# A change to a kernel

A Trainium2 kernel in raw Bass. Each change is traced through the code before it is run; then its result is given, and at the end why.

## The inputs

From the reference program:

~~~python
D_MODEL = 1024
BATCH = 1
SEQ = 1024
DEPTH = 1
CHUNK = 64
EPS = 1e-6
SSM_HEADS = 16
SSM_HEAD_DIM = 64
SSM_WIDTH = SSM_HEADS * SSM_HEAD_DIM
SSM_GROUPS = 2
D_STATE = 128
SSM_CONV = 4
XBC_WIDTH = SSM_WIDTH + 2 * SSM_GROUPS * D_STATE
ATTN_HEADS = 16
KV_HEADS = 4
HEAD_DIM = 64
ATTN_WIDTH = ATTN_HEADS * HEAD_DIM
KV_WIDTH = KV_HEADS * HEAD_DIM
WINDOW = 128
WINDOW_CHUNKS = WINDOW // CHUNK
ROPE_DIMS = HEAD_DIM // 4
ROPE_THETA = 500000.0
MIX_WIDTH = SSM_WIDTH + ATTN_WIDTH
IN_WIDTH = SSM_WIDTH + XBC_WIDTH + SSM_HEADS + ATTN_WIDTH + 2 * KV_WIDTH
D_FF = 2816
FFN_CONV = 3
kernel_name = 'hymba_ssd_swa_sink_convglu_block'
_drawn_inputs = setup_inputs
def setup_inputs(seed: int = 0) -> dict:
    key = jax.random.key(seed)
    ks = jax.random.split(key, 20)
    f32 = jnp.float32
    x = jax.random.normal(ks[0], (BATCH, SEQ, D_MODEL), f32)
    offset = jax.random.randint(ks[1], (BATCH, 1), 0, 1024) * CHUNK
    positions = (offset + jnp.arange(SEQ)[None, :]).astype(jnp.int32)
    norm_mix = 1.0 + 0.02 * jax.random.normal(ks[2], (DEPTH, D_MODEL), f32)
    w_in = jax.random.normal(ks[3], (DEPTH, D_MODEL, IN_WIDTH), f32) * D_MODEL ** -0.5
    conv_w = jax.random.normal(ks[4], (DEPTH, SSM_CONV, XBC_WIDTH), f32) * SSM_CONV ** -0.5
    conv_b = 0.02 * jax.random.normal(ks[5], (DEPTH, XBC_WIDTH), f32)
    dt0 = jnp.exp(jax.random.uniform(ks[6], (DEPTH, SSM_HEADS), f32, np.log(1e-3), np.log(1e-1)))
    dt_bias = dt0 + jnp.log(-jnp.expm1(-dt0))
    a_log = jnp.log(jax.random.uniform(ks[7], (DEPTH, SSM_HEADS), f32, 1.0, 16.0))
    d_skip = 1.0 + 0.1 * jax.random.normal(ks[8], (DEPTH, SSM_HEADS), f32)
    ssm_norm = 1.0 + 0.02 * jax.random.normal(ks[9], (DEPTH, SSM_WIDTH), f32)
    q_norm = 1.0 + 0.02 * jax.random.normal(ks[10], (DEPTH, HEAD_DIM), f32)
    k_norm = 1.0 + 0.02 * jax.random.normal(ks[11], (DEPTH, HEAD_DIM), f32)
    sinks = 0.5 * jax.random.normal(ks[12], (DEPTH, ATTN_HEADS), f32)
    w_out = jax.random.normal(ks[13], (DEPTH, MIX_WIDTH, D_MODEL), f32) * MIX_WIDTH ** -0.5
    norm_ffn = 1.0 + 0.02 * jax.random.normal(ks[14], (DEPTH, D_MODEL), f32)
    w_ffn_in = jax.random.normal(ks[15], (DEPTH, D_MODEL, 2 * D_FF), f32) * D_MODEL ** -0.5
    ffn_conv_w = jax.random.normal(ks[16], (DEPTH, FFN_CONV, D_FF), f32) * FFN_CONV ** -0.5
    ffn_conv_b = 0.02 * jax.random.normal(ks[17], (DEPTH, D_FF), f32)
    w_ffn_out = jax.random.normal(ks[18], (DEPTH, D_FF, D_MODEL), f32) * D_FF ** -0.5
    return {'x': x, 'positions': positions, 'norm_mix': norm_mix, 'w_in': w_in,
            'conv_w': conv_w, 'conv_b': conv_b, 'dt_bias': dt_bias, 'a_log': a_log,
            'd_skip': d_skip, 'ssm_norm': ssm_norm, 'q_norm': q_norm, 'k_norm': k_norm,
            'sinks': sinks, 'w_out': w_out, 'norm_ffn': norm_ffn, 'w_ffn_in': w_ffn_in,
            'ffn_conv_w': ffn_conv_w, 'ffn_conv_b': ffn_conv_b, 'w_ffn_out': w_ffn_out}
def setup_inputs(seed=0):
    import zlib
    import numpy as np
    out = dict(_drawn_inputs(seed))
    spreads = {}
    factors = {'norm_mix': 2.829,
     'conv_b': 2.997,
     'ssm_norm': 4.523,
     'q_norm': 8.0,
     'k_norm': 8.0,
     'sinks': 8.0,
     'norm_ffn': 4.507,
     'ffn_conv_b': 6.382,
     'd_skip': 40.526}
    for name, (base, spread) in spreads.items():
        noise = np.random.default_rng([zlib.crc32(name.encode()), seed]).standard_normal(out[name].shape)
        drawn = base * np.exp(spread * noise) if base else spread * noise
        out[name] = __import__('jax').numpy.asarray(drawn.astype(out[name].dtype))
    for name, factor in factors.items():
        out[name] = (out[name] * factor).astype(out[name].dtype)
    return out
~~~

## The kernel

This version passes the check below. Parts that the changes do not touch are left out, as marked.

~~~python
from contextlib import ExitStack
import numpy as np
import concourse.bass as bass
from concourse import mybir
F32 = mybir.dt.float32
F32R = mybir.dt.float32r
I32 = mybir.dt.int32
ACT = mybir.ActivationFunctionType
ALU = mybir.AluOpType
AX = mybir.AxisListType
ds = bass.ds
P = 128
L = 1024
D = 1024
NT = L // P
NK = D // P
HALF = 512
EPS = 1e-6
SSM_H, SSM_P, SSM_G, STATE, SSM_CONV = 16, 64, 2, 128, 4
SSM_W = SSM_H * SSM_P
HPG = SSM_H // SSM_G
XBC_W = SSM_W + 2 * SSM_G * STATE
NB_XBC = XBC_W // P
Q_H, KV_H, HD = 16, 4, 64
QK_H = Q_H + KV_H
CHUNK = 64
# ... lines 27 to 35 left out
KV_W = KV_H * HD
# ... lines 37 to 42 left out
GF = 2
NG = NF // GF
PB = 256
BIG = 1e30
PC_MIX, PC_FFN, PC_SSM, PC_CW = 0, NK, 2 * NK, 3 * NK
# ... lines 48 to 52 left out
class Room:
    def __init__(self, nc, ctx, stage):
        self.nc, self.ctx, self.stage, self.sems = nc, ctx, stage, []
    def sb(self, name, shape, dt=F32):
        return self.ctx.enter_context(self.nc.sbuf_tensor(f"{self.stage}_{name}", shape, dt))
    def ps(self, name, shape):
        return self.ctx.enter_context(self.nc.psum_tensor(f"{self.stage}_{name}", shape, F32))
    def sem(self, name):
        self.sems.append(self.nc.alloc_semaphore(f"{self.stage}_{name}"))
        return self.sems[-1]
# ... lines 63 to 65 left out
class Chain:
    def __init__(self, eng, sem, per=0):
        self.eng, self.sem, self.per, self.base, self.n = eng, sem, per, 0, 0
    def turn(self, i):
        self.base, self.n = i * self.per, 0
    def link(self, ins):
        ins.then_inc(self.sem, 1)
        self.n += 1
        self.eng.wait_ge(self.sem, self.base + self.n)
# ... lines 75 to 81 left out
    K = {}
# ... lines 83 to 98 left out
def constants(nc, r, a, K, psT):
# ... lines 100 to 105 left out
    turned, columns = r.sem("const_turned"), r.sem("columns")
# ... lines 107 to 148 left out
    def vector(dve):
        dve.wait_ge(rows_in, 16 * N_ROWS)
        nc.vector.tensor_copy(posf[:, :], posi[:, :]).then_inc(pos_ready, 1)
        dve.wait_ge(turned, 3)
        nc.vector.tensor_copy(pos[:, :], psT[:, 2 * P:2 * P + NT]).then_inc(pos_copied, 1)
        nc.vector.tensor_copy(K["pc1"][:, :], psT[:, 0:PC1]).then_inc(columns, 1)
        nc.vector.tensor_copy(K["pc2"][:, :], psT[:, P:P + PC2]).then_inc(columns, 1)
# ... lines 156 to 186 left out
def norm(nc, r, src, gain, K, x_sb, hT, psT, junk, xn, full):
    ssq, rstd, power = r.sb("ssq", [P, NT]), r.sb("rstd", [P, NT]), r.sb("power", [P, 1])
    x_in = [r.sem(f"x_in{t}") for t in range(NT)]
# ... lines 190 to 196 stand in the diff
            act.wait_ge(x_in[t], 16)
            if t:
                act.wait_ge(squared, t)
            nc.scalar.activation(junk, x_sb[:, t, :], ACT.Square, accum_out=ssq[:, t:t + 1]).then_inc(squared, 1)
        for t in range(3):
            square(t)
# ... lines 203 to 210 stand in the diff
        nc.gpsimd.memset(power[:, :], -0.5).then_inc(set_power, 1)
        pool.wait_ge(set_power, 1)
        for t in range(NT):
            one = slice(t, t + 1)
            pool.wait_ge(squared, t + 1)
# ... lines 216 to 222 stand in the diff
                dve.wait_ge(turned, t - 1)
            nc.vector.tensor_scalar(xn[t % 2], x_sb[:, t, :], rstd[:, t:t + 1], None, ALU.mult).then_inc(scaled, 1)
        def low(t):
            dve.wait_ge(gained, t + 1)
            dve.wait_ge(hi_done, t + 1)
            nc.vector.tensor_tensor(hT["lo"][:, :, t * P:(t + 1) * P], full[t % 2],
                                    hT["hi"][:, :, t * P:(t + 1) * P].bitcast(F32), ALU.subtract).then_inc(lo_done, 1)
# ... lines 230 to 237 stand in the diff
            nc.vector.tensor_tensor(full[t % 2], psT[t % 2], spread(K["pc1"][:, gain:gain + NK], P), ALU.mult).then_inc(gained, 1)
            if t + 2 < NT:
                scale(t + 2)
            if t:
                low(t - 1)
        low(NT - 1)
    def tensor(pe, t):
        pe.wait_ge(scaled, t + 1)
        if t >= 2:
            pe.wait_ge(gained, t - 1)
        for k in range(NK):
            ins = nc.tensor.transpose(psT[t % 2][:, k, :], xn[t % 2][:, k * P:(k + 1) * P], K["ident"][:, :])
        ins.then_inc(turned, 1)
    return {"scalar": scalar, "gpsimd": gpsimd, "vector": vector, "tensor": tensor, "turned": turned, "lo_done": lo_done}
def product(nc, out, w, h, first, last):
    for n, (a, b) in enumerate(PASSES):
        ins = nc.tensor.matmul(out, w[a], h[b], start=first and n == 0, stop=last and n == len(PASSES) - 1)
    return ins
def xbc(nc, r, a, K, hT, xbcT, S, mem, kv):
    w_in = a["w_in"].rearrange("o (k p) c -> p (o k) c", p=P)
    raw, w, ps, ps_dt, ps_sum, dtT = mem["raw_xbc"], mem["w"], mem["ps_xbc"], mem["ps_dt"], mem["ps_sum"], mem["dtT"]
    act_out, ps_dtT = mem["act_out"], mem["ps_t"][0:SSM_H, :, :].rearrange("p (a b) c -> p a (b c)", a=2)
    wdt_raw = r.sb("wdt_raw", [P, NK, SSM_H])
# ... lines 261 to 267 stand in the diff
    t1, t2, t3, t4 = (r.sb(f"t{n}", [P, NT, SSM_H]) for n in range(4))
    ea = r.sb("ea", [P, SSM_H])
    raw_in = [r.sem(f"raw_in{u}") for u in range(2)]
    stored = [r.sem(f"stored{u}") for u in range(2)]
    dt_in, dt_hi, dt_lo = r.sem("dt_in"), r.sem("dt_hi"), r.sem("dt_lo")
    w_hi, w_lo, mm, evac = r.sem("w_hi"), r.sem("w_lo"), r.sem("mm"), r.sem("evac")
    padded, conv_step, conv_done, silu = r.sem("padded"), r.sem("conv_step"), r.sem("conv_done"), r.sem("silu")
    dt_mm, dve_dt, act_dt, da_ready, sums = r.sem("dt_mm"), r.sem("dve_dt"), r.sem("act_dt"), r.sem("da_ready"), r.sem("sums")
    NP_ = NB_XBC // 2
    def sync(sp):
        const["sync"](sp)
        sp.dma_start(wdt_raw[:, :, :], w_in[:, :, DT0:DT0 + SSM_H]).then_inc(dt_in, 16)
        def body(i, first, last):
            for u in range(2):
                b = i * 2 + u
                if not first:
                    sp.wait_ge(w_hi, b - 1)
                    sp.wait_ge(w_lo, b - 1)
                if last and u == 0:
                    kv["sync"](sp, 0)
                sp.dma_start(raw[:, u], w_in[:, :, ds(b * P + XBC0, P)]).then_inc(raw_in[u], 16)
# ... lines 289 to 292 left out
    def scalar(act):
        def split(b, u):
            act.wait_ge(raw_in[u], (b - u) * 8 + 16)
            nc.scalar.activation(w["hi"][:, 1, :, u * P:(u + 1) * P], raw[:, u], ACT.Copy).then_inc(w_hi, 1)
        def body(i, first, last):
            for u in range(2):
# ... lines 299 to 310 left out
                if not first:
                    act.wait_ge(stored[u], i * 16)
                nc.scalar.activation(act_out[:, u], conv[:, :], ACT.Silu).then_inc(silu, 1)
                act.wait_ge(silu, b + 1)
                act.dma_start(xbcT[ds(b * P, P), :], act_out[:, u]).then_inc(stored[u], 16)
# ... lines 316 to 318 left out
        def decays():
            nc.scalar.activation(ea[:, :], K["alog"][:, :], ACT.Exp).then_inc(act_dt, 1)
            act.wait_ge(dve_dt, 2)
            nc.scalar.activation(t2[:, :, :], t2[:, :, :], ACT.Exp, scale=-1.0).then_inc(act_dt, 1)
            act.wait_ge(dve_dt, 3)
            nc.scalar.activation(t4[:, :, :], t3[:, :, :], ACT.Ln).then_inc(act_dt, 1)
        def decay_exps():
            act.wait_ge(dve_dt, 15)
# ... lines 327 to 344 stand in the diff
    def vector(dve):
        c = Chain(dve, conv_step, 2 * SSM_CONV - 2)
        def split(b, u):
            dve.wait_ge(w_hi, b + 1)
            nc.vector.tensor_tensor(w["lo"][:, 1, :, u * P:(u + 1) * P], raw[:, u], w["hi"][:, 1, :, u * P:(u + 1) * P].bitcast(F32), ALU.subtract).then_inc(w_lo, 1)
        def body(i, first, last):
            c.turn(i)
            for u in range(2):
# ... lines 353 to 362 left out
                for j in range(SSM_CONV - 2, -1, -1):
                    ins = nc.vector.scalar_tensor_tensor(conv[:, :], pre[:, j:j + L], tap(j), conv[:, :], ALU.mult, ALU.add)
# ... lines 365 to 373 left out
        def decays():
# ... lines 375 to 389 left out
            nc.vector.tensor_scalar(S["dA"][:, :, :], t1[:, :, :], -1.0, None, ALU.mult).then_inc(da_ready, 1)
        def decay_sums():
# ... lines 392 to 394 left out
            d.link(nc.vector.tensor_copy(t1[:, :, :], acs))
            nc.vector.tensor_scalar(S["nacs"][:, :, :], t1[:, :, :], -1.0, None, ALU.mult)
# ... lines 397 to 410 stand in the diff
        body(0, True, False)
# ... lines 412 to 422 stand in the diff
        def body(i, first, last):
            for u in range(2):
                b = i * 2 + u
                if first and u == 0:
                    continue
                pe.wait_ge(w_lo, b + 1)
                if not first:
                    pe.wait_ge(evac, b - 1)
                project_half(u, 0)
                project_half(u, 1).then_inc(mm, 1)
# ... lines 433 to 441 stand in the diff
            for k in range(NK):
                ins = product(nc, ps_dtT[:, half], {p: wdt[p][:, k, :] for p in w},
                              {p: hT[p][:, k, half * HALF:(half + 1) * HALF] for p in w}, k == 0, k == NK - 1)
        ins.then_inc(dt_mm, 1)
        project_half(0, 1).then_inc(mm, 1)
        pe.wait_ge(dt_copied, 1)
        for t in range(NT):
            ins = nc.tensor.transpose(ps_dt[:, t, :], dtT[:, t * P:(t + 1) * P], K["ident"][0:SSM_H, 0:SSM_H])
        ins.then_inc(dt_turned, 1)
# ... lines 451 to 464 stand in the diff
    NX = SSM_W // P
    HS = 4
    NS = SSM_H // HS
    raw, w, stage, xc, spread_dA, W, off, y, state = (mem[n] for n in ("raw", "w", "stage", "xc", "spread_dA", "W", "off", "y", "state"))
    xt, xdt, xw, xd = mem["x4"]
    bt = r.sb("bt", [P, SSM_G, P])
    ps, ps_x, ps_bc, ps_s, ps_y = (mem[n] for n in ("ps", "ps_x", "ps_bc", "ps_s", "ps_y"))
    raw_in, w_hi, w_lo = r.sem("raw_in"), r.sem("w_hi"), r.sem("w_lo")
    unit_mm, unit_evac = r.sem("unit_mm"), r.sem("unit_evac")
    stored = [r.sem(f"stored{u}") for u in range(2)]
# ... lines 475 to 504 left out
        def body(j, first):
            tile(j, 0, first)
            weights(sp, j * 2 + 2, False, j * PB + Z0)
            tile(j, 1, first)
            weights(sp, j * 2 + 3, False, j * PB + Q0)
# ... lines 510 to 527 left out
    def scalar(act):
        def split(n, u):
            act.wait_ge(unit_mm, (n - 1) * NU)
            split_hi(act, n, u)
# ... lines 532 to 552 left out
        def body(j, first, last):
            tile(j * 2, first)
            split(j * 2 + 3, 1)
            evacuate(j * 2 + 2, 0, ACT.Silu, j * PB, j * 16 + 16)
            tile(j * 2 + 1, False)
            if not last:
                split(j * 2 + 4, 0)
            evacuate(j * 2 + 3, 1, ACT.Copy, j * PB + SSM_W, j * 16 + 16)
# ... lines 561 to 567 left out
        for u in range(2):
            act.wait_ge(stored[u], 16 * (NJ + 1))
    def gpsimd(pool):
        def tile(t, u, first):
            for s in range(NS):
                if not first:
                    pool.wait_ge(decay_mm, t * NS - (NS - 1 - s))
# ... lines 575 to 580 stand in the diff
                pool.wait_ge(off_skip, t)
            nc.gpsimd.tensor_tensor(xdt[:, :, :], xt[:, :, :], scalars("dt", t), ALU.mult).then_inc(xdt_done, 1)
            nc.gpsimd.tensor_tensor(xw[:, :, :], xt[:, :, :], scalars("wend", t), ALU.mult).then_inc(xw_done, 1)
            nc.gpsimd.tensor_tensor(xd[:, :, :], xt[:, :, :], spread(K["dskip"][:, :], SSM_P), ALU.mult).then_inc(xd_done, 1)
# ... lines 585 to 588 left out
            pool.dma_start(y_out[ds(t * P, P), :], y[:, u].rearrange("p h q -> p (h q)")).then_inc(y_stored[u], 16)
        def body(j, first):
            for u in range(2):
                tile(j * 2 + u, u, first and u == 0)
        pool.wait_ge(da_ready, 1)
# ... lines 594 to 596 left out
    def vector(dve):
        def split(n, u):
            dve.wait_ge(unit_mm, (n - 1) * NU)
            split_lo(dve, n, u)
        def before(t, first):
            for s in range(NS):
# ... lines 603 to 605 left out
                for h in range(HS):
                    head = HS * s + h
                    ins = nc.vector.scalar_tensor_tensor(W[:, head, :], decays[s][:, h, :], S["nacs"][:, ds(t, 1), head],
# ... lines 609 to 630 left out
        def body(j, first, last):
            for u in range(2):
                t = j * 2 + u
                before(t, first and u == 0)
                if not (last and u == 1):
                    split(j * 2 + 3 + u, 1 - u)
                after(t, u, first and u == 0, None if first else j * 16)
# ... lines 638 to 644 left out
    def tensor(pe):
        def project(n, u, first=False):
            pe.wait_ge(w_lo, n + 1)
            for t in range(NT):
                m = t // 2
                if t % 2 == 0 and not (first and m < 2):
                    pe.wait_ge(unit_evac, n * NU + m - 1)
                for k in range(NK):
                    ins = product(nc, ps[:, m % 2, t % 2, :], {p: hT[p][:, k, t * P:(t + 1) * P] for p in w},
                                  {p: w[p][:, u, k, :] for p in w}, k == 0, k == NK - 1)
                if t % 2:
                    ins.then_inc(unit_mm, 1)
        def before(t, u, first, xc_full):
# ... lines 658 to 699 left out
        def body(j, first):
            for u in range(2):
                t = j * 2 + u
                before(t, u, first and u == 0, j * 16 + 16)
                project(j * 2 + 2 + u, u)
# ... lines 705 to 710 stand in the diff
            "first": {"sync": first_weights, "scalar": first_hi, "vector": first_lo}}
def scan_stage(nc, a, K, hT, xbcT, S, proj, y_out):
    with ExitStack() as ctx:
        r, rs = Room(nc, ctx, "xbc"), Room(nc, ctx, "scan")
        mem = {"raw": r.sb("raw", [P, NK, PB]), "w": {part: r.sb(f"w_{part}", [P, 2, NK, PB], F32R) for part in ("hi", "lo")}}
        mem["stage"] = r.sb("stage", [P, 2, NT, PB])
        mem["raw_xbc"] = mem["stage"][:, 0].rearrange("p t (a b) -> p (t a b)", b=P).rearrange("p (u k b) -> p u k b", u=2, b=P)
# ... lines 718 to 736 left out
        mem["ps_xbc"] = ps_xbc
        by_head = lambda ap: flat(ap).rearrange("p (h q) -> p h q", q=SSM_P)
        mem["ps_x"] = by_head(ps_xbc[:, 0])
        mem["ps_y"] = by_head(ps_xbc[:, 1])
        mem["ps_dt"] = ps_5[:, 0:P].rearrange("p (t h) -> p t h", h=SSM_H)
        mem["ps_bc"] = ps_5[:, :].rearrange("p (a g l) -> p a g l", a=2, l=P)
        mem["ps_const"], mem["ps_sum"] = ps_6[:, :], ps_6[:, :].rearrange("p (a b) -> p a b", a=2)
# ... lines 744 to 750 stand in the diff
            def _(sp):
                x["sync"](sp)
                sc["sync"](sp)
            @block.scalar
            def _(act):
                x["scalar"](act)
                sc["scalar"](act)
# ... lines 758 to 771 left out
def mix_stage(nc, a, K, proj, y_in, x_new):
# ... lines 773 to 775 left out
    QW, QKW = Q_H * HD, QK_H * HD
    ROWS = 2 * KV_H
    NW = 8
    WB = NM * 2 // NW
    with ExitStack() as ctx:
        r = Room(nc, ctx, "mix")
        with nc.sbuf_tensor("mix_w_raw", [P, NM, D], F32) as w_raw:
# ... lines 783 to 786 left out
        v_own, v_mixed = r.sb("v_own", [P, KV_W]), r.sb("v_mixed", [P, KV_W])
        yz, x_io = r.sb("yz", [P, 2, D]), r.sb("x_io", [P, D])
# ... lines 789 to 803 left out
        w_in = [r.sem(f"w_in{n}") for n in range(NW)]
        w_hi, w_lo = r.sem("w_hi"), r.sem("w_lo")
        qk_in, z_in, y_in_, x_in = r.sem("qk_in"), r.sem("z_in"), r.sem("y_in"), r.sem("x_in")
        v_own_in, v_own2_in, v_before_in = r.sem("v_own_in"), r.sem("v_own2_in"), r.sem("v_before_in")
# ... lines 808 to 810 left out
        qk_step, qk_read, qn_done, kd_done = r.sem("qk_step"), r.sem("qk_read"), r.sem("qn_done"), r.sem("kd_done")
        q_turned, k_turned, qT_done, kT_moved, kT_done = (r.sem(n) for n in ("q_turned", "k_turned", "qT_done", "kT_moved", "kT_done"))
        s_mm, top_step, ntop_done, exp_done = r.sem("s_mm"), r.sem("top_step"), r.sem("ntop_done"), r.sem("exp_done")
        inv_step, prob_done, prob_turned, probT_done, pv_mm = (r.sem(n) for n in ("inv_step", "prob_done", "prob_turned", "probT_done", "pv_mm"))
        at_hi, at_lo = r.sem("at_hi"), r.sem("at_lo")
        gated, y_squared, y_eps, y_rs_ready, y_scaled = (r.sem(n) for n in ("gated", "y_squared", "y_eps", "y_rs_ready", "y_scaled"))
        y_turned, gained, y_hi, y_lo = (r.sem(n) for n in ("y_turned", "gained", "y_hi", "y_lo"))
        out_mm, out_added = r.sem("out_mm"), r.sem("out_added")
        yt, zt = yz[:, 0], yz[:, 1]
        def piece(n):
            half, part = n // (NW // 2), n // (NW // 4) % 2
            row = (1 - part) * NK + n % (NW // 4) * WB
            return slice(row, row + WB), slice(half * HALF, (half + 1) * HALF)
        w_part = lambda which, n: w[which][:, piece(n)[0], piece(n)[1]]
        w_raw_part = lambda n: w_raw[:, piece(n)[0], piece(n)[1]]
        w_out_part = lambda n: w_out[:, piece(n)[0], piece(n)[1]]
# ... lines 827 to 835 stand in the diff
                qk_cols = slice(SSM_W, SSM_W + QKW)
                v_cols = slice(SSM_W + QKW, SSM_W + QKW + KV_W)
                def load_qk(t):
                    sp.dma_start(qk[:, :, :], proj[ds(t * P, P), qk_cols].rearrange("t (h d) -> t h d", d=HD)).then_inc(qk_in, 16)
                def load_yz(t):
                    sp.dma_start(yt, y_in[ds(t * P, P), :]).then_inc(y_in_, 16)
                    sp.dma_start(zt, proj[ds(t * P, P), 0:SSM_W]).then_inc(z_in, 16)
                def store(t):
                    sp.wait_ge(out_added, t * 2 + 2)
                    sp.dma_start(x_new[ds(t * P, P), :], x_io[:, :]).then_inc(x_out, 16)
                    sp.wait_ge(x_out, t * 16 + 16)
                def body(t, stores, loads_qk, loads):
                    if stores:
                        store(t - 2)
                        sp.dma_start(x_io[:, :], x[ds((t - 1) * P, P), :]).then_inc(x_in, 16)
                    if loads:
                        sp.wait_ge(y_turned, t + 1)
                        load_yz(t + 1)
                    if loads_qk:
                        sp.wait_ge(qk_read, t + 2)
                        load_qk(t + 2)
                    if loads:
                        sp.wait_ge(pv_mm, t * 2 + 2)
                        sp.dma_start(v_own[:, :], proj[ds(t * P + P, P), v_cols]).then_inc(v_own_in, 16)
                        sp.dma_start(v_mixed[0:CHUNK, :], proj[ds(t * P + P, CHUNK), v_cols]).then_inc(v_own2_in, 16)
                        sp.dma_start(v_mixed[CHUNK:, :], proj[ds(t * P + CHUNK, CHUNK), v_cols]).then_inc(v_before_in, 16)
                load_qk(0)
                load_yz(0)
                sp.dma_start(v_own[:, :], proj[0:P, v_cols]).then_inc(v_own_in, 16)
                sp.dma_start(v_mixed[0:CHUNK, :], proj[0:CHUNK, v_cols]).then_inc(v_own2_in, 16)
                for n in range(NW):
                    sp.dma_start(w_raw_part(n), w_out_part(n)).then_inc(w_in[n], 16)
                sp.dma_start(x_io[:, :], x[0:P, :]).then_inc(x_in, 16)
                sp.wait_ge(qk_read, 1)
                load_qk(1)
                body(0, False, True, True)
                body(1, False, True, True)
                with sp.Fori(2, NT - 2) as t:
                    body(t, True, True, True)
                body(NT - 2, True, False, True)
                body(NT - 1, True, False, False)
                store(NT - 2)
                sp.dma_start(x_io[:, :], x[(NT - 1) * P:, :]).then_inc(x_in, 16)
                store(NT - 1)
            @block.scalar
            def _(act):
                def split(n):
                    act.wait_ge(w_in[n], 16)
                    nc.scalar.activation(w_part("hi", n), w_raw_part(n), ACT.Copy).then_inc(w_hi, 1)
# ... lines 885 to 899 left out
                def body(t, first, last):
# ... lines 901 to 903 left out
                    nc.scalar.activation(qT[:, :, :, :].rearrange("p u b c -> p b u c"), ps_t[:, :, :].rearrange("p b (u c) -> p b u c", u=2), ACT.Copy).then_inc(qT_done, 1)
                    if not last:
# ... lines 906 to 928 stand in the diff
            @block.gpsimd
            def _(pool):
                def prepare(t):
# ... lines 932 to 937 left out
                    nc.gpsimd.tensor_tensor(yt, yt, zt, ALU.mult).then_inc(gated, 1)
# ... lines 939 to 949 left out
            def _(dve):
# ... lines 951 to 953 left out
                def split(n):
                    dve.wait_ge(w_hi, n + 1)
                    nc.vector.tensor_tensor(w_part("lo", n), w_raw_part(n), w_part("hi", n).bitcast(F32), ALU.subtract).then_inc(w_lo, 1)
# ... lines 957 to 966 left out
                def rotate_qk(t, first):
                    cos, sin = (repeat(K[n][:, ds(t, 1), :].rearrange("p o f -> p (o f)"), QK_H) for n in ("cos", "sin"))
                    x1, x2 = qn[:, :, 0:RH], qn[:, :, RH:ROPE]
                    for n, (src, wave) in enumerate(((x1, cos), (x2, sin), (x2, cos), (x1, sin))):
                        ins = nc.vector.tensor_tensor(rope[:, n], src, wave, ALU.mult)
# ... lines 972 to 994 left out
                def probs(t, u, keys):
# ... lines 996 to 999 left out
                    nc.vector.tensor_tensor(p, p, spread(inv[:, u], keys), ALU.mult).then_inc(prob_done, 1)
                def body(t, first, last):
# ... lines 1002 to 1009 left out
                        sum_qk(t + 1)
# ... lines 1011 to 1029 stand in the diff
                                            mix["hi"][:, NK:, :].bitcast(F32), ALU.subtract).then_inc(at_lo, 1)
                    dve.wait_ge(y_hi, t + 1)
# ... lines 1032 to 1040 stand in the diff
                scale_y(0)
                tiles(dve, body)
                for half in range(2):
                    add_out(NT - 1, half)
            @block.tensor
            def _(pe):
                def project(t, half, part):
                    if half == 0:
                        pe.wait_ge(y_lo if part else at_lo, t + 1)
                    pe.wait_ge(w_lo, (half * 2 + part + 1) * NW // 4)
                    cols = slice(half * HALF, (half + 1) * HALF)
                    for n in range(NK):
                        m = n if part else NK + n
                        ins = product(nc, ps_o[:, half], {p: mix[p][:, m, :] for p in w}, {p: w[p][:, m, cols] for p in w},
                                      n == 0 and not part, n == NK - 1 and part == 1)
                    if part:
                        ins.then_inc(out_mm, 1)
# ... lines 1058 to 1140 left out
def ffn_stage(nc, a, K, hT, x_sb, src, out):
    w_in = a["w_ffn_in"].rearrange("o (k p) c -> p (o k) c", p=P)
    w_down = a["w_ffn_out"].rearrange("o (f p) c -> p (o f) c", p=P)
    LEAD = FFN_CONV - 1
    NPART = 2 * GF
    NOUT = 2 * NT
    with ExitStack() as ctx:
# ... lines 1148 to 1155 left out
        ps_in = r.ps("ps_in", [P, 2, 2, HALF])
        ps_out = r.ps("ps_out", [P, 4, HALF])
        full = r.sb("full", [P, 2, NK, P])
        nm = norm(nc, r, src, PC_FFN, K, x_sb, hT, [ps_out[:, 2 * u:2 * u + 2, :].rearrange("p a (b c) -> p (a b) c", c=P) for u in range(2)],
# ... lines 1160 to 1162 left out
        w_hi, w_lo, down_hi, down_lo = r.sem("w_hi"), r.sem("w_lo"), r.sem("down_hi"), r.sem("down_lo")
        in_mm, evac, conv_step, conv_done, silu = r.sem("in_mm"), r.sem("evac"), r.sem("conv_step"), r.sem("conv_done"), r.sem("silu")
# ... lines 1165 to 1171 left out
        with nc.Block() as block:
            @block.sync
            def _(sp):
                def body(g, first, last):
                    for q in range(NPART):
                        if not (first and q < 2):
                            sp.wait_ge(w_hi, g * NPART + q - 1)
                            sp.wait_ge(w_lo, g * NPART + q - 1)
                        col = g * (GF * P) + (q // 2) * P + (q % 2) * D_FF
                        sp.dma_start(raw[:, q % 2], w_in[:, :, ds(col, P)]).then_inc(raw_in[q % 2], 16)
                        if q == 1:
                            if not first:
                                sp.wait_ge(down_lo, g)
                            else:
                                sp.wait_ge(nm["turned"], NT)
                            sp.dma_start(down_raw[:, :, :], w_down[:, ds(g * GF, GF), :]).then_inc(down_in, 16)
# ... lines 1188 to 1193 left out
            def _(act):
                def split(g, q, first):
                    act.wait_ge(raw_in[q % 2], g * 32 + 16 * (q // 2) + 16)
                    if not first:
                        act.wait_ge(in_mm, (g - 1) * NPART + q + 1)
                    nc.scalar.activation(w["hi"][:, q], raw[:, q % 2], ACT.Copy).then_inc(w_hi, 1)
                def body(g, first, last):
                    for c in range(GF):
# ... lines 1202 to 1204 left out
                        act.wait_ge(in_mm, g * NPART + 2 * c + 1)
# ... lines 1206 to 1209 left out
                        nc.scalar.activation(pre[:, LEAD:], ps_in[:, 0].rearrange("p a b -> p (a b)"), ACT.Copy).then_inc(evac, 1)
# ... lines 1211 to 1217 left out
                        if c == 1 and not last:
                            split(g + 1, 0, False)
                            split(g + 1, 1, False)
                        act.wait_ge(hid_done, g * GF + c + 1)
# ... lines 1222 to 1229 stand in the diff
                nm["gpsimd"](pool)
            @block.vector
            def _(dve):
                cc = Chain(dve, conv_step, GF * (FFN_CONV - 1))
                def split(g, q, first):
                    dve.wait_ge(w_hi, g * NPART + q + 1)
                    nc.vector.tensor_tensor(w["lo"][:, q], raw[:, q % 2], w["hi"][:, q].bitcast(F32), ALU.subtract).then_inc(w_lo, 1)
# ... lines 1237 to 1240 left out
                def body(g, first, last):
                    cc.turn(g)
                    for c in range(GF):
# ... lines 1244 to 1254 left out
                        nc.vector.scalar_tensor_tensor(conv[:, :], pre[:, 0:L], tap(0), conv[:, :], ALU.mult, ALU.add).then_inc(conv_done, 1)
# ... lines 1256 to 1262 left out
                        dve.wait_ge(in_mm, g * NPART + 2 * c + 2)
                        nc.vector.tensor_tensor(conv[:, :], ps_in[:, 1].rearrange("p a b -> p (a b)"), conv[:, :], ALU.mult).then_inc(hid_done, 1)
                        dve.wait_ge(hid_hi, f + 1)
                        nc.vector.tensor_tensor(hid["lo"][:, c], conv[:, :], hid["hi"][:, c].bitcast(F32), ALU.subtract).then_inc(hid_lo, 1)
                    cc.close()
# ... lines 1268 to 1293 stand in the diff
                    pe.wait_ge(down_lo, g + 1)
                    for n in range(NOUT):
                        t, half = n // 2, n % 2
                        if n >= 4:
                            pe.wait_ge(added, g * NOUT + n - 3)
                        elif not first:
                            pe.wait_ge(added, g * NOUT + n - 3)
                        for c in range(GF):
                            ins = product(nc, ps_out[:, n % 4], {p: hid[p][:, c, t * P:(t + 1) * P] for p in w},
                                          {p: down[p][:, c, half * HALF:(half + 1) * HALF] for p in w}, c == 0, c == GF - 1)
# ... lines 1304 to 1310 stand in the diff
    proj = nc.dram_tensor("proj_scratch", [L, SSM_W + QK_H * HD + KV_W], F32, kind="Internal").ap()
    y = nc.dram_tensor("y_scratch", [L, SSM_W], F32, kind="Internal").ap()
    x_new = nc.dram_tensor("x_new_scratch", [L, D], F32, kind="Internal").ap()
    with ExitStack() as ctx:
        keep = Room(nc, ctx, "keep")
        K = constant_tiles(keep)
        with ExitStack() as first:
            r = Room(nc, first, "in")
            S = {n: r.sb(n, [P, NT, SSM_H]) for n in ("dt", "dA", "nacs", "eacs", "cdec", "wend")}
            hT = {part: r.sb(f"hT_{part}", [P, NK, L], F32R) for part in ("hi", "lo")}
            scan_stage(nc, a, K, hT, xbcT, S, proj, y)
        mix_stage(nc, a, K, proj, y, x_new)
        with ExitStack() as second:
            r = Room(nc, second, "up")
            hT = {part: r.sb(f"hT_{part}", [P, NK, L], F32R) for part in ("hi", "lo")}
# ... lines 1326 to 1342 left out
~~~

## The check

Each version is built for the chip and then run in the instruction-level simulator with its race detector on. The run must end, and the outputs must be finite and agree with the reference within bounds. A version can fail by a data race, a semaphore race, a deadlock, NaN or inf, wrong values, a read of memory that it has not written, or a refusal by the build. The simulator fills memory that was never written with NaN and refuses most reads of bytes that still belong to an earlier tile. The race detector takes semaphore waits and drains, with what follows from them, as order. Queue order serves between TensorE's matmuls and transposes, except in the row-tile case below; on another engine it does not order a compute instruction's write after an earlier compute instruction's read, whatever the distance. It also counts as data races, when nothing orders them, two engines on one PSUM bank and 32-partition quadrant, reads included; two matmuls from different row tiles of one tiling mode into one bank and quadrant; and two Pool instructions in which different Q7 cores both read or both write the same 16 partitions, the cores being counted from each operand's start partition. A wait on an engine's compute instruction covers its earlier compute instructions. Most reads of SBUF or PSUM bytes last written under another tensor's name are refused, padding included.

## Change 1, to the kernel above

~~~diff
--- before.py
+++ after.py
@@ -190,7 +190,7 @@
     squared, meaned, rstd_ready = r.sem("squared"), r.sem("meaned"), r.sem("rstd_ready")
     scaled, turned, gained = r.sem("scaled"), r.sem("turned"), r.sem("gained")
     hi_done, lo_done, set_power = r.sem("hi_done"), r.sem("lo_done"), r.sem("set_power")
-    def scalar(act, before_last):
+    def scalar(act, at_half):
         for t in range(NT):
             act.dma_start(x_sb[:, t, :], src[t * P:(t + 1) * P, :]).then_inc(x_in[t], 16)
         def square(t):
@@ -203,8 +203,8 @@
         for t in range(NT):
             if t + 3 < NT:
                 square(t + 3)
-            if t == NT - 1:
-                before_last()
+            if t == NT // 2:
+                at_half()
             act.wait_ge(gained, t + 1)
             nc.scalar.activation(hT["hi"][:, :, t * P:(t + 1) * P], full[t % 2], ACT.Copy).then_inc(hi_done, 1)
     def gpsimd(pool):
@@ -216,7 +216,7 @@
             nc.gpsimd.tensor_scalar(rstd[:, one], ssq[:, one], 1.0 / D, EPS, ALU.mult, ALU.add).then_inc(meaned, 1)
             pool.wait_ge(meaned, t + 1)
             nc.gpsimd.tensor_tensor(rstd[:, one], rstd[:, one], power[:, :], ALU.pow).then_inc(rstd_ready, 1)
-    def vector(dve, before_last):
+    def vector(dve, at_half):
         def scale(t):
             dve.wait_ge(rstd_ready, t + 1)
             if t >= 2:
@@ -230,8 +230,8 @@
         scale(0)
         scale(1)
         for t in range(NT):
-            if t == NT - 1:
-                before_last()
+            if t == NT // 2:
+                at_half()
             dve.wait_ge(turned, t + 1)
             if t >= 2:
                 dve.wait_ge(lo_done, t - 1)
@@ -261,7 +261,7 @@
     wdt = {part: r.sb(f"wdt_{part}", [P, NK, SSM_H], F32R) for part in ("hi", "lo")}
     pre = r.sb("pre", [P, SSM_CONV - 1 + L])
     conv = r.sb("conv", [P, L])
-    dt_copied, dt_turned = r.sem("dt_copied"), r.sem("dt_turned")
+    decays_made, dt_copied, dt_turned = r.sem("decays_made"), r.sem("dt_copied"), r.sem("dt_turned")
     const = constants(nc, r, a, K, mem["ps_const"])
     nm = norm(nc, r, a["x"].rearrange("o t d -> (o t) d"), PC_MIX, K, mem["x_sb"], hT,
               [mem["ps_t"], ps[:, 1].rearrange("p a (b c) -> p (a b) c", c=P)], mem["junk"], [mem["xn"][:, 0], mem["xn"][:, 1]], [mem["full"][:, 0], mem["full"][:, 1]])
@@ -327,18 +327,18 @@
             nc.scalar.activation(S["eacs"][:, :, :], t1[:, :, :], ACT.Exp).then_inc(act_dt, 1)
             nc.scalar.activation(S["cdec"][:, :, :], ps_sum[:, 1, 0:NT * SSM_H].rearrange("p (t h) -> p t h", h=SSM_H), ACT.Exp).then_inc(act_dt, 1)
             nc.scalar.activation(t2[:, :, :], t2[:, :, :], ACT.Exp).then_inc(act_dt, 1)
-        def before_last():
+        def at_half():
             dt_split()
             split(0, 0)
-        nm["scalar"](act, before_last)
+        nm["scalar"](act, at_half)
         split(1, 1)
         const["scalar_waves"](act)
         body(0, True, False)
         decays()
         with act.Fori(1, NP_ - 1) as i:
             body(i, False, False)
+        body(NP_ - 1, False, True)
         decay_exps()
-        body(NP_ - 1, False, True)
     def gpsimd(pool):
         const["gpsimd"](pool)
         nm["gpsimd"](pool)
@@ -397,14 +397,14 @@
             d.link(nc.vector.tensor_tensor(t2[:, :, :], tot, t1[:, :, :], ALU.subtract))
             d.link(nc.vector.memset(t3[:, 0, 0:1], 0.0))
             dve.wait_ge(act_dt, 6)
-            d.link(nc.vector.tensor_tensor(S["wend"][:, :, :], t2[:, :, :], S["dt"][:, :, :], ALU.mult))
-        def before_last():
+            nc.vector.tensor_tensor(S["wend"][:, :, :], t2[:, :, :], S["dt"][:, :, :], ALU.mult).then_inc(decays_made, 1)
+        def at_half():
             dve.wait_ge(dt_hi, 1)
             nc.vector.tensor_tensor(wdt["lo"][:, :, :], wdt_raw[:, :, :], wdt["hi"][:, :, :].bitcast(F32), ALU.subtract).then_inc(dt_lo, 1)
             split(0, 0)
         nc.vector.memset(pre[:, 0:SSM_CONV - 1], 0.0).then_inc(padded, 1)
         const["vector"](dve)
-        nm["vector"](dve, before_last)
+        nm["vector"](dve, at_half)
         split(1, 1)
         const["vector_waves"](dve)
         copy_dt()
@@ -412,11 +412,11 @@
         decays()
         with dve.Fori(1, NP_ - 1) as i:
             body(i, False, False)
+        body(NP_ - 1, False, True)
         decay_sums()
-        body(NP_ - 1, False, True)
     def tensor(pe):
-        def project_half(u, half):
-            for k in range(NK):
+        def project_half(u, half, ks=range(NK)):
+            for k in ks:
                 ins = product(nc, ps[:, u, half], {p: w[p][:, 1, k, u * P:(u + 1) * P] for p in w},
                               {p: hT[p][:, k, half * HALF:(half + 1) * HALF] for p in w}, k == 0, k == NK - 1)
             return ins
@@ -433,9 +433,12 @@
         const["tensor"](pe)
         for t in range(NT):
             nm["tensor"](pe, t)
-        pe.wait_ge(w_lo, 1)
-        pe.wait_ge(nm["lo_done"], NT // 2)
-        project_half(0, 0)
+            if t == NT - 3:
+                pe.wait_ge(w_lo, 1)
+                pe.wait_ge(nm["lo_done"], NT // 2)
+                project_half(0, 0, range(NK // 2))
+            if t == NT - 2:
+                project_half(0, 0, range(NK // 2, NK))
         pe.wait_ge(dt_lo, 1)
         for half in range(2):
             pe.wait_ge(nm["lo_done"], (half + 1) * NT // 2)
@@ -451,14 +454,14 @@
         body(0, True, False)
         with pe.Fori(1, NP_ - 1) as i:
             body(i, False, False)
+        body(NP_ - 1, False, True)
         pe.wait_ge(da_ready, 1)
         dA = S["dA"][:, :, :].rearrange("p t h -> p (t h)")
         nc.tensor.matmul(ps_sum[:, 0, 0:NT * SSM_H], K["tri"][:, :], dA, start=True, stop=True)
         nc.tensor.matmul(ps_sum[:, 1, 0:NT * SSM_H], K["ones"][:, :], dA, start=True, stop=True).then_inc(sums, 1)
-        body(NP_ - 1, False, True)
     return {"sync": sync, "scalar": scalar, "gpsimd": gpsimd, "vector": vector, "tensor": tensor,
-            "stored": stored, "da_ready": da_ready, "mm": mm}
-def scan(nc, r, a, K, hT, xbcT, S, proj, y_out, mem, xbc_stored, xbc_mm, da_ready):
+            "stored": stored, "da_ready": da_ready, "decays_made": decays_made, "mm": mm}
+def scan(nc, r, a, K, hT, xbcT, S, proj, y_out, mem, xbc_stored, xbc_mm, da_ready, decays_made):
     w_in = a["w_in"].rearrange("o (k p) c -> p (o k) c", p=P)
     proj_v = proj.rearrange("(t p) c -> p t c", p=P)
     xbc_v = xbcT.rearrange("(b p) l -> p b l", p=P)
@@ -575,6 +578,8 @@
                 heads = S["dA"][:, ds(t, 1), HS * s:HS * (s + 1)].rearrange("p o h -> p (o h)")
                 nc.gpsimd.tensor_tensor(spread_dA[:, s], repeat(K["tri"][:, :], HS), spread(heads, P), ALU.mult).then_inc(dA_spread, 1)
             pool.wait_ge(x_copied, t + 1)
+            if first:
+                pool.wait_ge(decays_made, 1)
             if not first:
                 pool.wait_ge(y_mm, t)
                 pool.wait_ge(state_mm, t)
@@ -705,6 +710,7 @@
                 after(t, u, first and u == 0)
         project(0, 0, True)
         project(1, 1)
+        pe.wait_ge(decays_made, 1)
         pe.wait_ge(state_faded, 1)
         turns(pe, body)
     return {"sync": sync, "scalar": scalar, "gpsimd": gpsimd, "vector": vector, "tensor": tensor,
@@ -744,7 +750,7 @@
         mem["ps_s"] = ps_6[:, :].rearrange("p (h l) -> p h l", l=P)
         first = {}
         x = xbc(nc, r, a, K, hT, xbcT, S, mem, first)
-        sc = scan(nc, rs, a, K, hT, xbcT, S, proj, y_out, mem, x["stored"], x["mm"], x["da_ready"])
+        sc = scan(nc, rs, a, K, hT, xbcT, S, proj, y_out, mem, x["stored"], x["mm"], x["da_ready"], x["decays_made"])
         first.update(sc["first"])
         with nc.Block() as block:
             @block.sync
@@ -827,9 +833,15 @@
         flat = lambda ap: ap.rearrange("p a b -> p (a b)")
         def tiles(eng, body):
             body(0, True, False)
-            with eng.Fori(1, NT - 1) as t:
+            body(1, False, False)
+            with eng.Fori(2, NT - 1) as t:
                 body(t, False, False)
             body(NT - 1, False, True)
+        PIECES = {(0, "u0"): [0], (0, "u1"): [1], (0, "end"): [2, 3], (1, "begin"): [4], (1, "u0"): [5], (1, "u1"): [6], (1, "late"): [7]}
+        def split_at(t, place, split):
+            if isinstance(t, int):
+                for n in PIECES.get((t, place), []):
+                    split(n)
         with nc.Block() as block:
             @block.sync
             def _(sp):
@@ -906,23 +918,23 @@
                         act.wait_ge(kd_done, t + 1)
                         square_qk(t + 1)
                     keys0 = CHUNK if first else P
+                    split_at(t, "begin", split)
                     exps(t, 0, keys0)
-                    if first:
-                        split(0)
+                    split_at(t, "u0", split)
                     exps(t, 1, P)
                     copy_probT(t, 0, keys0)
+                    split_at(t, "u1", split)
                     if not last:
                         square_y(t + 1)
                     copy_probT(t, 1, P)
+                    split_at(t, "late", split)
                     act.wait_ge(pv_mm, t * 2 + 2)
                     if not first:
                         act.wait_ge(out_mm, t * 2)
                     nc.scalar.activation(mix["hi"][:, NK:, :], ps_a[:, :, :, :].rearrange("p a b c -> p a (b c)"), ACT.Copy).then_inc(at_hi, 1)
                     act.wait_ge(gained, t + 1)
                     nc.scalar.activation(mix["hi"][:, 0:NK, :], full[:, :, :], ACT.Copy).then_inc(y_hi, 1)
-                    if first:
-                        for n in range(1, NW):
-                            split(n)
+                    split_at(t, "end", split)
                 square_qk(0)
                 square_y(0)
                 tiles(act, body)
@@ -1011,19 +1023,21 @@
                     dve.wait_ge(y_turned, t + 1)
                     nc.vector.tensor_tensor(full[:, :, :], ps_t[:, :, :], spread(K["pc1"][:, PC_SSM:PC_SSM + NK], P), ALU.mult).then_inc(gained, 1)
                     keys0 = CHUNK if first else P
+                    split_at(t, "begin", split)
                     tops(t, 0, keys0)
+                    split_at(t, "u0", split)
                     probs(t, 0, keys0)
                     tops(t, 1, P)
                     if not first:
                         add_out(t - 1, 0)
-                    else:
-                        split(0)
                     if not last:
                         scale_qk(t + 1)
                     probs(t, 1, P)
+                    split_at(t, "u1", split)
                     if not last:
                         rotate_qk(t + 1, False)
                         scale_y(t + 1)
+                    split_at(t, "late", split)
                     tc.close(), ic.close()
                     dve.wait_ge(at_hi, t + 1)
                     nc.vector.tensor_tensor(mix["lo"][:, NK:, :], ps_a[:, :, :, :].rearrange("p a b c -> p a (b c)"),
@@ -1032,9 +1046,7 @@
                     nc.vector.tensor_tensor(mix["lo"][:, 0:NK, :], full[:, :, :], mix["hi"][:, 0:NK, :].bitcast(F32), ALU.subtract).then_inc(y_lo, 1)
                     if not first:
                         add_out(t - 1, 1)
-                    else:
-                        for n in range(1, NW):
-                            split(n)
+                    split_at(t, "end", split)
                 sum_qk(0)
                 scale_qk(0)
                 rotate_qk(0, True)
@@ -1222,8 +1234,7 @@
                         if not first:
                             act.wait_ge(out_mm, g * NOUT)
                         nc.scalar.activation(hid["hi"][:, c], conv[:, :], ACT.Copy).then_inc(hid_hi, 1)
-                nm["scalar"](act, lambda: split(0, 0, True))
-                split(0, 1, True)
+                nm["scalar"](act, lambda: (split(0, 0, True), split(0, 1, True)))
                 groups(act, body)
             @block.gpsimd
             def _(pool):
@@ -1268,26 +1279,25 @@
                     for n in range(NOUT):
                         add(g, n)
                 nc.vector.memset(pre[:, 0:LEAD], 0.0).then_inc(padded, 1)
-                nm["vector"](dve, lambda: split(0, 0, True))
-                split(0, 1, True)
+                nm["vector"](dve, lambda: (split(0, 0, True), split(0, 1, True)))
                 groups(dve, body)
             @block.tensor
             def _(pe):
+                def project_half(q, half, ks=range(NK)):
+                    for k in ks:
+                        ins = product(nc, ps_in[:, q % 2, half], {p: w[p][:, q, k, :] for p in w},
+                                      {p: hT[p][:, k, half * HALF:(half + 1) * HALF] for p in w}, k == 0, k == NK - 1)
+                    return ins
                 def project(g, q, first):
                     c, kind = q // 2, q % 2
                     pe.wait_ge(w_lo, g * NPART + q + 1)
                     if not first:
                         pe.wait_ge(hid_done if kind else evac, g * GF + c)
-                    for half in range(2):
-                        if first:
-                            pe.wait_ge(nm["lo_done"], (half + 1) * NT // 2)
-                        for k in range(NK):
-                            ins = product(nc, ps_in[:, kind, half], {p: w[p][:, q, k, :] for p in w},
-                                          {p: hT[p][:, k, half * HALF:(half + 1) * HALF] for p in w}, k == 0, k == NK - 1)
-                    ins.then_inc(in_mm, 1)
+                    project_half(q, 0)
+                    project_half(q, 1).then_inc(in_mm, 1)
                 def body(g, first, last):
-                    for q in range(1, NPART):
-                        project(g, q, first and q == 1)
+                    for q in range(2 if first else 1, NPART):
+                        project(g, q, False)
                     if not last:
                         project(g + 1, 0, False)
                     pe.wait_ge(hid_lo, (g + 1) * GF)
@@ -1304,7 +1314,17 @@
                         ins.then_inc(out_mm, 1)
                 for t in range(NT):
                     nm["tensor"](pe, t)
-                project(0, 0, True)
+                    if t == NT - 3:
+                        pe.wait_ge(w_lo, 1)
+                        pe.wait_ge(nm["lo_done"], NT // 2)
+                        project_half(0, 0, range(NK // 2))
+                    if t == NT - 2:
+                        project_half(0, 0, range(NK // 2, NK))
+                pe.wait_ge(w_lo, 2)
+                project_half(1, 0)
+                pe.wait_ge(nm["lo_done"], NT)
+                project_half(0, 1).then_inc(in_mm, 1)
+                project_half(1, 1).then_inc(in_mm, 1)
                 groups(pe, body)
 def build(nc, a, out):
     xbcT = nc.dram_tensor("xbcT_scratch", [XBC_W, L], F32, kind="Internal").ap()
~~~

### Trace

1. Hunks in order.
 - norm scalar and vector: the callback moves from t=7 to t=NT//2=4. It runs the splits that write `w`, `wdt` and signal `dt_hi`, `dt_lo`, `w_hi`, `w_lo`.
 - xbc: new semaphore `decays_made`; `decay_exps` and `decay_sums` and the `sums` matmuls move after the last `body`; `wend` signals `decays_made` instead of linking.
 - xbc tensor: `project_half(0, 0)` into `ps[:, 0, 0]` is cut in two, issued after norm tiles 5 and 6.
 - scan: Pool and PE wait `decays_made` once; the argument is passed through.
 - mix: `tiles` peels body 1; the eight weight splits spread over tiles 0 and 1 by `PIECES`.
 - ffn: both first splits at t=4; first projections cut up around the norm, into `ps_in`; `body` starts at q=2 when first.

2. Does the callback at t=4 deadlock? ACT has issued square(7) and passed `gained` 4. DVE gave `gained` 4 at t=3, then waits `dt_hi` 1 and `w_hi` 1. ACT's callback needs loads only, as far as the printed `split` shows. DVE then gives `w_lo` 1 before it waits `turned` 5. It closes, since ACT's callback needs none of DVE's t=4 work. What `mem["x_sb"]` and `mem["junk"]` alias is in lines left out.

3. Early projection in xbc. After `nm["tensor"](pe, 5)`, PE waits `w_lo` 1 and `lo_done` 4. `low(3)` runs in DVE's t=4 trip, after `gained` 5; that needs `turned` 5, given by PE tile 4. PE tile 5 needs `scaled` 6 (DVE t=3) and `gained` 4. No cycle. The operands are hT columns 0:512, tiles 0 to 3, which `lo_done` 4 covers, with hi covered through the `hi_done` wait in `low`. The output is `ps[:, 0, 0]`; transposes go to `mem["ps_t"]` (even t) and `ps[:, 1]` (odd t), so the open group's bank is not touched by the tile 6 transposes between k=3 and k=4. Start is at k=0 and stop at k=7, so the accumulation stays one group.

4. What did the removed PE waits also order? Before, PE issued all eight tiles, then `pe.wait_ge(w_lo, 1)` and `pe.wait_ge(dt_lo, 1)`. Both signals came from DVE's callback at t=7, which follows DVE's t=6 instruction, the one with `gained` 7. So those waits also covered the read of `psT[0]` for tile 6. Now both come at t=4, after `gained` 4 only. What follows on PE is:
 - `for half in range(2): pe.wait_ge(nm["lo_done"], (half + 1) * NT // 2)`, so for half 0 it is `lo_done` 4;
 - `product(nc, ps_dtT[:, half], ...)`.
 The hunk and the lines after it print this place whole.

5. Where is `ps_dtT`? `mem["ps_t"][0:SSM_H, :, :].rearrange("p (a b) c -> p a (b c)", a=2)`: partitions 0 to 15 of `ps_t`, half 0 being k blocks 0 to 3, one 2 KiB bank. `norm` receives `mem["ps_t"]` as `psT[0]`, which tile 6 fills. Its reader is DVE's `tensor_tensor(full[t % 2], psT[t % 2], ...)` at t=6, with `.then_inc(gained, 1)` to 7. That read covers all partitions and both halves.

6. Is any other PE wait after that read? PE's waits up to the dt matmul of half 0:
 - tile 5: `scaled` 6, `gained` 4; then `w_lo` 1, `lo_done` 4;
 - tile 6: `scaled` 7, `gained` 5; then the second part of the projection, no wait;
 - tile 7: `scaled` 8, `gained` 6; eight transposes into `ps[:, 1]`;
 - then `dt_lo` 1, `lo_done` 4.
 DVE's order: t=5 gives `gained` 6, `scale(7)` gives `scaled` 8, `low(4)` gives `lo_done` 5; only then does t=6 give `gained` 7. Each signal PE waits for precedes `gained` 7. ACT is no path either, since PE waits on no ACT signal made after it. The DVE read at t=6 and the PE write of half 0 are therefore unordered.

7. Could timing hide it? DVE starts the tile 6 read after `turned` 7; PE issues half of a projection and eight transposes before the dt matmuls. Even if the read usually ends first, no wait says so. The Trainium skill's PSUM page says that TensorE and VectorE touching one bank and quadrant together raise a collision, and that guarding is by bank and quadrant. Half 0 also overwrites tile 6's transposed values on partitions 0 to 15 if early. Half 1 waits `lo_done` 8, which follows every `gained`, so only half 0 is exposed.

8. `decays_made`. DVE increments it once, at `wend`. Its wait covers earlier DVE results such as `nacs`; `act_dt` 6, awaited just before `wend`, covers ACT's `eacs` and `cdec`. Pool waits before reading `wend`, and PE before its turns. `body(NP_-1)` no longer stands after the sums, and the sums matmuls need only `da_ready`. No cycle appears in the printed lines; apart from its first weights, `scan` follows xbc on each queue.

9. Mix. ACT and DVE use the same order 0 to 7. At t=1 DVE does split(4), tops 0, split(5), which needs `w_hi` 6; ACT gives that after `exps(1, 0)`, which needs tops 0 only. split(6) on ACT follows `copy_probT(1, 0)`, which DVE has fed with `probs(1, 0)`. `add_out(0, 0)` needs PE's `w_lo` (0*2+1+1)*8/4 = 4, and DVE has issued five by then. `add_out(0, 1)` needs `w_lo` 8; split(7) is at "late", before it and before DVE waits `at_hi` 2. ACT's `out_mm` wait of 2 also follows its own split(7). The dictionary is consulted only for integer t, and both peeled bodies pass integers. This closes.

10. Ffn. `ps_in` is apart from `ps_out`, which the norm uses. PE waits `w_lo` 1 and `lo_done` 4 after tile 5, then `w_lo` 2 and `lo_done` 8 before any half 1. `in_mm` reaches 1 for q=0 and 2 for q=1, as ACT and DVE count. `project(0, 2)` then waits `w_lo` 3 and `evac` 1. The first writes of `ps_out` after the norm's transposes come after `lo_done` 8, so the xbc fault has no twin here.

11. Weighing. One fault was found, and it comes early, in the first block: the dt projection of half 0 writes a bank of `ps_t` that DVE reads for tile 6, because `dt_lo` and `w_lo` are now given three tiles earlier. The missing order holds on every schedule, so the race detector should report it. The other places closed, apart from aliases in lines left out. The forecast is a data race on PSUM.

Verdict before the run: it fails with a data race (chance of passing: 5 in 100).

### Result

The version failed with a data race.

~~~text
PsumBankConflict: PSUM bank conflict (core 0): PE WRITE(xbc_ps_t) and the earlier DVE READ(xbc_ps_t) both use PSUM bank 0, partitions 0-31, and nothing orders them: the earlier instruction is DVE instruction #27 and engine PE is only synchronized with DVE instructions through #25.
Prior Instruction I-879 : DVE TensorTensor wait:S[xbc_lo_done]>=5 out=[dt.float32@xbc_x4_set:[[4096, 128], [1, 1024]]] in=[dt.float32@xbc_ps_t_set:[[1024, 128], [1, 1024]], dt.float32@keep_pc1_set:[[84, 128], [1, 8], [0, 128]]] op=AluOpType.mult  update:S[xbc_gained]++1
Current Instruction I-1731 :  PE Matmult wait:S[xbc_lo_done]>=4 out=[dt.float32@xbc_ps_t_set:[[1024, 16], [1, 512]]] in=[dt.float32r@in_hT_hi_set:[[8192, 128], [1, 512]], dt.float32r@xbc_wdt_hi_set:[[128, 128], [1, 16]]] start_tensor_calc=True stop_tensor_calc=False tile_size=(128, 32) tile_position=(0, 0) 
~~~

## Trying a fix

Steps 4 to 6 found this fault. The message's `PE WRITE(xbc_ps_t)`, waiting `xbc_lo_done` 4, is the half 0 dt matmul; DVE #27 is the read of `psT[0]` for t=6 that updates `gained`, and PE is ordered only through #25. `low(5)` follows that read, so `lo_done` 6 supplies the order.

~~~diff
--- before.py
+++ after.py
@@ -442,5 +442,5 @@
         pe.wait_ge(dt_lo, 1)
         for half in range(2):
-            pe.wait_ge(nm["lo_done"], (half + 1) * NT // 2)
+            pe.wait_ge(nm["lo_done"], NT if half else NT - 2)
             for k in range(NK):
                 ins = product(nc, ps_dtT[:, half], {p: wdt[p][:, k, :] for p in w},
~~~

In DVE's t=6 trip `low(5)` comes after the read with `gained` 7, so waiting for `lo_done` 6 covers that read. PE has already issued tiles 6 and 7, and `low(5)` needs `gained` 6 and `hi_done` 6, so no cycle arises. Half 1 still waits for 8. The remaining risk is a second fault that the first one hid: an alias of the early weight splits, or mix's PE order around `w_lo` 6 and 8, both partly in left-out lines. Chance of passing: 83 in 100.

The patched version passed the check.

The patched version passed, which confirms that `lo_done` 6 closes the reported race in the simulator; it was not run on a chip. This is a cure: PE's write of half 0 now follows DVE's read. It orders slightly more than needed, since it also waits for `low(5)` and its `hi_done` 6. Half 0 gives up its start at `lo_done` 4; the rest of the change stands, and the printed code shows no other place to mend.

## Why change 1 failed

The deciding rule is in the check: two engines on one PSUM bank and quadrant need an order. Before the change, the callback ran in DVE's t=7 trip, so the `dt_lo` 1 that PE awaited came after the tile 6 read and covered it. The Trainium skill's PSUM page says that such an overlap raises PSUM_COLLISION and gives wrong data, so a chip is exposed whenever timing lets the two meet.

The trace in hindsight. The forecast before the first run was right. Steps 4 to 6 decided it: the lost order, the shared bank, and the list of PE waits, of which `scaled` 8 comes latest in DVE's order. One count is false. Step 9 says "DVE has issued five by then" of `add_out(0, 0)`; pieces 0 to 3, 4 at "begin" and 5 at "u0" precede it, so six are issued. The needed `w_lo` 4 is met either way. The result settles step 7's timing question for the checker: no wait orders the pair. Steps 2 and 11 left aliases of unprinted lines open; the message does not settle them, but the patched version passed with them as they are. It kept the t=4 callback, `decays_made` and `PIECES`, which supports steps 8 to 10 in the simulator only.

To carry over. When work that raises a semaphore is moved earlier on its engine, list what the old wait also covered by its place in the queue, and check each buffer or PSUM bank used after that wait for a conflicting access by the signalling engine that now comes later than the signal and that no other wait covers.
